# A change to a kernel

A Trainium2 kernel in raw Bass. Each change is traced through the code before it is run; then its result is given, and at the end why.

## The inputs

From the reference program:

~~~python
D_MODEL = 1024
BATCH = 1
SEQ = 256
DEPTH = 2
DEC_BATCH = 8
DEC_SEQ = 1
PAST_LEN = 2048
PAGE_SIZE = 128
N_EVEN = (DEPTH + 1) // 2
N_ODD = DEPTH // 2
MIX_WIDTH = D_MODEL
GLA_HEADS = 4
GLA_VALUE = MIX_WIDTH // 2
GLA_DV = GLA_VALUE // GLA_HEADS
GLA_DK = GLA_DV // 2
GLA_LOWRANK = 16
GATE_NORMALIZER = 16.0
GLA_CHUNK = 64
CONV_CH = MIX_WIDTH - GLA_VALUE
CONV_K = 3
IN0_WIDTHS = (GLA_HEADS * GLA_DK, GLA_HEADS * GLA_DK, GLA_VALUE, GLA_VALUE, GLA_LOWRANK,
              CONV_CH, CONV_CH, CONV_CH)
IN0_DIM = sum(IN0_WIDTHS)
S5_WIDTH = D_MODEL
S5_GROUP = 16
S5_GROUPS = S5_WIDTH // S5_GROUP
S5_STATE = 64
D_FF = 11 * 256
N_EXPERTS = 8
TOP_K = 2
D_FF_EXPERT = 7 * D_MODEL // 2
EPS = 1e-6
kernel_name = "hybrid_gla_shortconv_s5_moe_decode_step"
~~~

The reference program's inputs, by name, type and shape:

~~~text
x_prompt: float32 [1, 256, 1024]
x_sample: float32 [8, 1, 1024]
c_prompt: float32 [1, 1024]
c_sample: float32 [8, 1024]
state_gla: float32 [8, 1, 4, 64, 128]
state_conv: float32 [8, 1, 2, 512]
state_s5_re: float32 [8, 1, 64, 64]
state_s5_im: float32 [8, 1, 64, 64]
w_ada: float32 [2, 1024, 6144]
b_ada: float32 [2, 6144]
g_norm: float32 [2, 4, 1024]
w_in0: float32 [1, 1024, 3088]
w_gate_up: float32 [1, 16, 256]
b_gate_up: float32 [1, 256]
g_head_norm: float32 [1, 128]
w_conv: float32 [1, 3, 512]
w_out0: float32 [1, 1024, 1024]
w_ffn_gate: float32 [1, 1024, 2816]
w_ffn_up: float32 [1, 1024, 2816]
w_ffn_down: float32 [1, 2816, 1024]
w_in1: float32 [1, 1024, 1024]
s5_a_re: float32 [1, 64, 64]
s5_a_im: float32 [1, 64, 64]
s5_log_dt: float32 [1, 64]
s5_b_re: float32 [1, 64, 64, 16]
s5_b_im: float32 [1, 64, 64, 16]
s5_c_re: float32 [1, 64, 16, 64]
s5_c_im: float32 [1, 64, 16, 64]
s5_d: float32 [1, 64, 16]
w_glu: float32 [1, 1024, 2048]
w_router: float32 [1, 1024, 8]
w_exp_gate: float32 [1, 8, 1024, 3584]
w_exp_up: float32 [1, 8, 1024, 3584]
w_exp_down: float32 [1, 8, 3584, 1024]
~~~

## The kernel

This version passes the check below. Parts that the changes do not touch are left out, as marked.

~~~python
from contextlib import ExitStack
import numpy as np
import concourse.bass as bass
from concourse import mybir
ALU = mybir.AluOpType
ACT = mybir.ActivationFunctionType
AX = mybir.AxisListType
F32 = mybir.dt.float32
F32R = mybir.dt.float32r
I32 = mybir.dt.int32
P = 128
D = 1024
KT = D // P
# ... lines 14 to 21 left out
QUAD = 32
# ... lines 23 to 104 left out
def hybrid_trunk(nc, x_prompt, x_sample, c_prompt, c_sample, state_gla, state_conv, state_s5_re, state_s5_im,
# ... lines 106 to 109 left out
    with ExitStack() as ctx:
# ... lines 111 to 113 left out
        def sem(name):
            return ctx.enter_context(nc.semaphore(name))
        ring = [sb(f"ring{i}", [P, PIECE]) for i in range(RING)]
        with ExitStack() as plain:
            plain_hi, plain_lo = ([plain.enter_context(nc.sbuf_tensor(f"plain_{n}{i}", [P, HALF], F32)) for i in range(3)]
# ... lines 119 to 129 left out
        csT = sb("csT", [P, KT, QUAD])
# ... lines 131 to 134 left out
        ident = sb("ident", [P, P])
# ... lines 136 to 142 left out
        group_mask = sb("group_mask", [P, 2])
# ... lines 144 to 153 left out
        bank = [ctx.enter_context(nc.psum_tensor(f"bank{i}", [P, W], F32)) for i in range(8)]
# ... lines 155 to 168 left out
        def bview(ap, shape, *dims):
            for d in dims:
                ap = ap.unsqueeze(d)
            return ap.broadcast_to(shape)
# ... lines 173 to 207 left out
        b_steps = [view(5808 + 2048 * i, S5T, 4, 16) for i in range(2)]
        s_out_rows = view(5808, 4, P)
        s5_rows = view(7920, 16, P, rows=S5T)
        b_raw = view(9968, 2, W)
        c_now = view(9968, 2, S5T, 16)
        cols = view(10992, 8, S5T)
        steps_t = view(11248, CHUNKS)
        s_last = view(11312, 2, S5T)
        s_state = view(11376, 2, NS, S5T)
        s_in = view(11888, 2, NS, S5T)
        log_dt = view(12080, 4, rows=S5T)
        d_col = view(12400, S5T)
        not_first = view(12432, CHUNKS)
        hT_flat = hT[:, :, :].rearrange("p a b -> p (a b)")
        c_raw = shaped(hT_flat[:, 0:1024], (2, S5T, 16))
        s_rows = shaped(hT_flat[:, 1024:1536], (2, TP))
        s_tmp = shaped(hT_flat[:, 1536:2048], (2, NS, S5T))
        c_steps = [shaped(w[2][:, :], (S5T, 4, 16)) for w in (plain_hi, plain_lo)]
        turn_cos = shaped(fT_flat[:, 0:2048], (KT, 4, CHUNKS))
        turn_sin = shaped(sq_flat[:, 0:2048], (KT, 4, CHUNKS))
        pads, mats = plain_hi[0:2], plain_lo[0:2]
        turns, turn_tmp = (shaped(w[1][:, :], (S5T, CHUNKS)) for w in (plain_hi, plain_lo))
        b_pad = [shaped(x[:, 0:1024], (2, 4, P)) for x in pads]
        c_pad = [shaped(x[:, 1024:2048], (2, 4, P)) for x in pads]
# ... lines 232 to 237 stand in the diff
        zg_sig = view(6400, 4, T)
        x_tok = view(0, 3, D)
        def two(at, *shape):
            n = int(np.prod(shape))
            return [shaped(parts[:, at + n * i:at + n * i + n], shape) for i in range(2)]
        xg = two(0, KT, P)
        g_act = view(4096, 2, W)
        h_act = view(5120, 2, W)
        h_t = [two(2048 + 2 * W * i, W) for i in range(2)]
        y_job = view(7168, 2, W)
        pick = view(8192, 3, P)
        x_raw = view(8192, D)
        slots = view(9224, P)
        before = view(9352, P)
        logits_t = view(9480, T, rows=EXPERTS)
        lg = view(9744, 3, EXPERTS)
        sel = view(9768, 3, EXPERTS)
        ex = view(9792, 3, EXPERTS)
        comb = view(9816, 3, EXPERTS)
        slot_of = view(9840, 3, EXPERTS)
        valid = view(9864, 3)
        m_tok = view(9868, 3)
        d_tok = view(9872, 3)
        row_of = view(9876, 3, EXPERTS)
# ... lines 262 to 270 left out
        earlier = view(10344, EXPERTS, EXPERTS)
# ... lines 272 to 289 left out
        y_rows = nc.dram_tensor("y_rows", (P * (JOBS + 1), D), F32).ap()
        ring_loaded = [sem(f"ring_loaded{i}") for i in range(RING)]
        half_loaded = [sem(f"half_loaded{i}") for i in range(HALVES)]
        c_loaded, vec_loaded, x_loaded, small_loaded, s0_loaded, router_loaded = (
            sem(n) for n in ("c_loaded", "vec_loaded", "x_loaded", "small_loaded", "s0_loaded",
                             "router_loaded"))
        consts_ready, v_step, p_step, a_step, t_step = (
            sem(n) for n in ("consts_ready", "v_step", "p_step", "a_step", "t_step"))
        start_t, start_copied, cs_ready, cs_cleared = (
            sem(n) for n in ("start_t", "start_copied", "cs_ready", "cs_cleared"))
        acc_full, acc_free, row_t, mod_ready = (sem(n) for n in ("acc_full", "acc_free", "row_t", "mod_ready"))
        sq_ready, ms_ready, root_ready, scaled_ready, h_ready, x_ready, pre_ready = (
            sem(n) for n in ("sq_ready", "ms_ready", "root_ready", "scaled_ready", "h_ready", "x_ready", "pre_ready"))
        z_full, z_copied, gate_parts, b_ready, exps_ready, kd_ready, qk_ready = (
            sem(n) for n in ("z_full", "z_copied", "gate_parts", "b_ready", "exps_ready", "kd_ready", "qk_ready"))
        tok_full, tok_copied, att_full, att_masked, ds_full, s_ready = (
            sem(n) for n in ("tok_full", "tok_copied", "att_full", "att_masked", "ds_full", "s_ready"))
        spread_ready, kv_full, kv_added, mixed_o, mixed_y, conv_u = (
            sem(n) for n in ("spread_ready", "kv_full", "kv_added", "mixed_o", "mixed_y", "conv_u"))
        osq_ready, oms_ready, oroot_ready, q_split, o_sample_full = (
            sem(n) for n in ("osq_ready", "oms_ready", "oroot_ready", "q_split", "o_sample_full"))
        s5_loaded, c_raw_loaded, s5_rows_ready, exp_ready, trig_ready, s5_cols_t, s5_cols = (
            sem(n) for n in ("s5_loaded", "c_raw_loaded", "s5_rows_ready", "exp_ready", "trig_ready", "s5_cols_t",
                             "s5_cols"))
        steps_ready, c_now_ready, turns_ready, table_ready, table_saved, cos_loaded, sin_loaded, u_cleared, k_cleared, u_first, u_second = (
# ... lines 315 to 322 stand in the diff
                             "y_used", "y_moved"))
        last_copied, gelu_ready, s5_t, s5_out, glu_ready, s5_stored = (
            sem(n) for n in ("last_copied", "gelu_ready", "s5_t", "s5_out", "glu_ready", "s5_stored"))
        logits_full, logits_copied, lg_full, xt_full, xt_copied, moe_consts, lg_ready, sel_ready, pos_full, jobs_ready = (
            sem(n) for n in ("logits_full", "logits_copied", "lg_full", "xt_full", "xt_copied", "moe_consts",
                             "lg_ready", "sel_ready", "pos_full", "jobs_ready"))
        part_hi, part_lo = sem("part_hi"), sem("part_lo")
        over_ready = sem("over_ready")
        early_units_used, hi_ready, lo_ready = (sem(n) for n in ("early_units_used", "hi_ready", "lo_ready"))
        gath_full, xg_hi_ready, xg_lo_ready, gate_full, up_full, g_ready, h_act_ready, ht_full, ht_hi_ready, ht_lo_ready, down_done = (
            sem(n) for n in ("gath_full", "xg_hi_ready", "xg_lo_ready", "gate_full", "up_full", "g_ready", "h_act_ready",
                             "ht_full", "ht_hi_ready", "ht_lo_ready", "down_done"))
        y_ready, pick_ready, rows_ready, x_zeroed, x_scattered, x_raw_loaded, y_row_stored, y_last_stored = (
            sem(n) for n in ("y_ready", "pick_ready", "rows_ready", "x_zeroed", "x_scattered", "x_raw_loaded",
                             "y_row_stored", "y_last_stored"))
        y_gathered = [sem(f"y_gathered{b}") for b in range(3)]
        y_weighted, y_mixed, y_ms_ready, y_root_ready, out_ready = (
            sem(n) for n in ("y_weighted", "y_mixed", "y_ms_ready", "y_root_ready", "out_ready"))
        outs_t, outs_copied_act, outs_copied_dve, y_stored = (
            sem(n) for n in ("outs_t", "outs_copied_act", "outs_copied_dve", "y_stored"))
        hid_ready, out_done = sem("hid_ready"), sem("out_done")
        pieces, at = [], 0
        for _, k, n in PIECES:
            pieces.append((dense_rows[at:at + P * k * n].rearrange("(p k n) -> p k n", k=k, n=n), k, n))
            at += P * k * n
# ... lines 348 to 366 left out
        def place(ks, r, s):
            src = uT[QUAD * r:QUAD * r + QUAD, ks, 0:TP].rearrange("p k (c s) -> p k c s", s=4)[:, :, :, s]
            return u_in[QUAD * s:QUAD * s + QUAD, ks, r, NS:NS + CHUNKS], src
        def from_chunks(ks, r, s):
            to = hT[QUAD * r:QUAD * r + QUAD, ks, 0:TP].rearrange("p k (c s) -> p k c s", s=4)[:, :, :, s]
            return to, y_tok[QUAD * s:QUAD * s + QUAD, ks, r, :]
# ... lines 373 to 380 left out
        def split_dense_hi(act, n):
# ... lines 382 to 386 left out
            act.activation(hi, raw, ACT.Copy).then_inc(hi_ready, 1)
# ... lines 388 to 412 left out
        def split_hi(act, j, u):
            if u % 2 == 0:
                act.wait_ge(half_loaded[u // 2 % HALVES], loaded_count(j, u // 2))
            act.activation(hi_slots[u % AHEAD], raw_unit(u), ACT.Copy).then_inc(hi_ready, 1)
# ... lines 417 to 517 left out
        def _(pool):
            count = [0]
            def step(ins):
                count[0] += 1
                ins.then_inc(p_step, 1)
                pool.wait_ge(p_step, count[0])
            step(pool.memset(ident[:, :], 0.0))
            pool.affine_select(out=ident[:, :], in_=ident[:, :], compare_op=ALU.not_equal, fill=1.0, base=0,
# ... lines 526 to 528 left out
            for i in range(P // QUAD):
                step(pool.affine_select(out=fold[:, :], in_=fold[:, :], compare_op=ALU.not_equal, fill=1.0,
                                        base=-QUAD * i, pattern=[[-1, NC]], channel_multiplier=1))
# ... lines 532 to 564 left out
            def wc(j, n):
                return bview(vecB[:, 66 + 4 * j:70 + 4 * j], [P, 4, n], 2)
# ... lines 567 to 619 left out
            def pad_c(k):
                if k >= 2:
                    pool.wait_ge(y_full, k - 1)
                for i in range(2):
                    mask = (half_rows, minus_half_rows)[i]
                    ins = pool.tensor_tensor(c_pad[k % 2][:, i, :, :].rearrange("q r (s g o) -> q (r s) g o", g=2, o=16),
                                             bview(c_steps[i][:, 4 * k:4 * k + 4, :, :].rearrange("q r s o -> q (r s) o"),
                                                   [P, 16, 2, 16], 2),
                                             bview(mask[:, :], [P, 16, 2, 16], 1, 3), ALU.mult)
                ins.then_inc(c_pad_ready, 1)
# ... lines 630 to 638 left out
            for k in range(KT + 1):
                if k < KT:
                    wk = work[k % 2]
                    pool.tensor_tensor(decay[k % 2], bview(cols[:, 3, 4 * k:4 * k + 4], [P, 4, CHUNKS], 2),
                                       bview(not_first, [P, 4, CHUNKS], 1), ALU.mult)
# ... lines 644 to 711 left out
        def _(act):
# ... lines 713 to 715 left out
            def step(ins):
                count[0] += 1
                ins.then_inc(a_step, 1)
                act.wait_ge(a_step, count[0])
# ... lines 720 to 728 left out
            def evac(out, func=ACT.Copy, rows=P, n=T, **more):
# ... lines 730 to 754 left out
            def token_parts(ks):
                act.activation(h_parts[0][:, ks, :], hT[:, ks, :], ACT.Copy).then_inc(part_hi, 1)
# ... lines 757 to 768 left out
            def last_states(j):
                act.wait_ge(xre_ready, j + 1)
                act.wait_ge(xim_ready, j + 1)
                act.activation(s_last[:, :, j], xri[j % 3][:, :, TP - 1], ACT.Copy)
                act.activation(s_out[:, :, :, j], xri[j % 3][:, :, TP:T], ACT.Copy).then_inc(last_copied, 1)
# ... lines 774 to 839 left out
            act.activation(oT.rearrange("p (a g) t -> p a t g", g=2)[:, :, TP:T, :], o_samples, ACT.Copy)
# ... lines 841 to 891 left out
            ada(13)
            for t in range(KT):
                evac_f(t)
                if t == 3:
                    act.wait_ge(steps_ready, 1)
                    for i in range(2):
                        ins = act.activation(c_now[:, i, :, :], c_raw[:, i, :, :], ACT.Copy, scale=(1.0, -1.0)[i])
                    ins.then_inc(c_now_ready, 1)
                    act.wait_ge(turns_ready, 1)
                    act.activation(turn_tmp, turns, ACT.Sin, scale=TWO_PI).then_inc(table_ready, 1)
                    act.wait_ge(table_ready, 1)
                    step(act.activation(turns, turns, ACT.Abs))
                    act.activation(turns, turns, ACT.Sin, scale=-TWO_PI, bias=half_pi[:, :]).then_inc(table_ready, 1)
                if t == 5:
                    split_dense_hi(act, 38)
                    act.wait_ge(table_saved, 32)
                    split_dense_hi(act, 39)
            root()
            ada(14)
            squares_of_x(1)
            ada(15)
            root()
            affine(1, 0, 2)
            ada(16)
# ... lines 916 to 922 stand in the diff
                                             b_steps[i][:, 4 * k:4 * k + 4, :, :].rearrange("q r s i -> q (r s) i"),
                                             ACT.Copy, scale=half_rows[:, g:g + 1])
                ins.then_inc(b_pad_ready, 1)
            for t in range(KT):
                evac(uT[:, t, :])
                if t == 1:
                    split_dense_hi(act, 40)
                if t == 3:
                    split_dense_hi(act, 41)
                if t == 5:
                    act.wait_ge(acc_full, dense_halves[40][2])
                    pad_b(0)
            def b_mats(k):
                act.wait_ge(tr_full, k + 1)
# ... lines 937 to 942 stand in the diff
                if k >= 2:
                    act.wait_ge(y_full, k - 1)
                for to, at, n, step_ in ((0, 0, 4, 3), (0, 1, 1, 2), (1, 2, 1, 2), (2, 3, 1, 2), (0, 2, 2, 1), (0, 3, 1, 0)):
                    ins = act.activation(k_mat[k % 2][QUAD * to:QUAD * (to + n), :, step_, :],
                                         k_pad[k % 2][QUAD * at:QUAD * (at + n), :, :], ACT.Copy)
                ins.then_inc(k_mat_ready, 1)
            def sample_states(k):
                if k >= 2:
                    act.wait_ge(y_full, k - 1)
                for i in range(2):
                    ins = act.activation(x_in[k % 2][:, i, :, 0:NS],
                                         s_state[:, i, :, 4 * k:4 * k + 4].rearrange("q s r -> q r s"), ACT.Copy)
                ins.then_inc(xs_ready, 1)
            def last_states(k):
                act.wait_ge(xre_ready, k + 1)
                act.wait_ge(xim_ready, k + 1)
                act.activation(s_last[:, :, 4 * k:4 * k + 4], x_in[k % 2][:, :, :, NS + CHUNKS], ACT.Copy)\
                    .then_inc(last_copied, 1)
            def gelu(k):
                act.wait_ge(y_full, k + 1)
                out = bank[4][:, 0:4 * (NS + CHUNKS)].rearrange("q (r c) -> q r c", r=4)
# ... lines 964 to 974 stand in the diff
                    act.wait_ge(u_cleared, 1)
                    for s_ in range(4):
                        act.activation(*place(slice(4, 8), k + 1, s_), ACT.Copy)
                    for at, s_ in ((0, 0), (CHUNKS + NS, 3)):
                        ins = act.activation(u_in[QUAD * s_:QUAD * s_ + QUAD, 4:8, k + 1, at:at + NS],
                                             uT[QUAD * (k + 1):QUAD * (k + 1) + QUAD, 4:8, TP:T], ACT.Copy)
                    if k == 2:
                        ins.then_inc(u_second, 1)
                if k < KT:
                    sample_states(k)
                    k_mats(k)
                if k < 3:
                    ada(17 + k)
                if 1 <= k <= KT:
                    last_states(k - 1)
                if k >= 2:
                    gelu(k - 2)
                if k == KT:
                    ada(20)
                    split_dense_hi(act, 42)
            act.wait_ge(y_used, KT)
            for r in range(2):
                for s_ in range(4):
                    act.activation(*from_chunks(slice(4, 8), r, s_), ACT.Copy)
            act.activation(hT[0:QUAD, :, TP:T], y_one[0:QUAD, :, 0, :], ACT.Copy)
            act.activation(hT[QUAD:2 * QUAD, :, TP:T], y_one[0:QUAD, :, 1, :], ACT.Copy).then_inc(y_moved, 1)
            ada(21)
            act.wait_ge(c_pad_ready, KT)
# ... lines 1003 to 1007 left out
            for i in range(2):
                act.wait_ge(s5_t, i + 1)
                if i == 0:
                    act.activation(out_rows.rearrange("q a b -> q (a b)"), bank[7][0:S5T, 0:256], ACT.Copy)\
                        .then_inc(s5_out, 1)
                else:
                    act.activation(s_out_rows.rearrange("q a b -> q (a b)"), bank[4][:, :], ACT.Copy)\
# ... lines 1015 to 1032 left out
            act.activation(logits_t, bank[7][0:EXPERTS, 0:T], ACT.Copy).then_inc(logits_copied, 1)
            for n in range(6):
# ... lines 1035 to 1038 left out
                act.activation(x_tok[0:rows, n // 2, W * (n % 2):W * (n % 2) + W], bank[n % 4][0:rows, :], ACT.Copy)\
# ... lines 1040 to 1042 left out
            def xg_hi(j, half):
                act.wait_ge(gath_full, 2 * j + half + 1)
                act.activation(xg[0][:, 4 * half:4 * half + 4, :].rearrange("q a b -> q (a b)"),
                               bank[7 if half == 0 else 2][:, :], ACT.Copy).then_inc(xg_hi_ready, 1)
# ... lines 1047 to 1052 left out
            def job(j):
                def ht_hi(c):
                    act.wait_ge(ht_full, NCHK * j + c + 1)
                    act.activation(h_t[c % 2][0], bank[6][:, :], ACT.Copy).then_inc(ht_hi_ready, 1)
                for u in range(NU):
# ... lines 1058 to 1073 left out
                    if h == NH - 1:
                        act.wait_ge(y_row_stored, 16 * j + 16)
                        act.activation(y_job[:, 0, :], bank[4][:, :], ACT.Copy).then_inc(y_ready, 1)
            for_jobs(act, job)
            act.activation(act_table[:, :], half_pi[:, :], ACT.Sqrt)
            for i in range(0, 10, 2):
                act.wait_ge(outs_t, i + 1)
                to, rows = turned(i)
                act.activation(to, bank[TAIL_BANKS[i % 6]][0:rows, :], ACT.Copy).then_inc(outs_copied_act, 1)
            def weighted(b):
                rows = P if b < 2 else NS
                act.wait_ge(y_gathered[b], 32)
                act.activation(y_second[b][0:rows, :], y_second[b][0:rows, :], ACT.Copy,
# ... lines 1087 to 1102 left out
        def _(dve):
            count = [0]
            norms = [0]
            def step(ins):
                count[0] += 1
                ins.then_inc(v_step, 1)
                dve.wait_ge(v_step, count[0])
            def mod_rows(i):
# ... lines 1111 to 1114 left out
                dve.tensor_tensor(modT[l][:, 4 * j:4 * j + 4, :], rows, bview(b, [P, 4, NC], 2), ALU.add)\
                    .then_inc(mod_ready, 1)
            def coefs(l, part, which):
                g = [bview(vecB[:, (4 * l + 2 * part + j) * KT:(4 * l + 2 * part + j + 1) * KT], [P, KT, NC], 2)
# ... lines 1119 to 1130 left out
            wide_rstd = bview(rstd[:, TP:T], [P, KT, NS], 1)
# ... lines 1132 to 1208 left out
            for a in range(2):
                ins = dve.tensor_tensor(q_halves[:, a, :, :], bview(pT[:, Q + a, TP:T], [P, NS, 2], 2),
                                        bview(half_rows[:, :], [P, NS, 2], 1), ALU.mult)
# ... lines 1212 to 1225 left out
            for b in range(2):
                dve.wait_ge(att_full, b + 1)
                dve.tensor_tensor(attn[:, b, :].rearrange("p (h i) -> p h i", i=P),
                                  bank[6 + b][:, :].rearrange("p (h i) -> p h i", i=P),
                                  bview(attn_mask, [P, H, P], 1), ALU.mult).then_inc(att_masked, 1)
# ... lines 1231 to 1252 left out
            step(dve.tensor_tensor(s0, s0, bview(alpha, [P, NS, 2, P], 3), ALU.mult))
            def spread_values(h):
# ... lines 1255 to 1257 left out
                dve.tensor_tensor(spread_v[:, h % 2, :, :], bview(vs_tok[:, P * h:P * h + P], [NS, NS, P], 1),
                                  bview(ident[0:NS, 0:NS], [NS, NS, P], 2), ALU.mult).then_inc(spread_ready, 1)
# ... lines 1260 to 1306 left out
            def prepare(part):
                V = dve
                if part == 0:
                    V.wait_ge(exp_ready, 1)
                    dt = bview(log_dt[:, 2:4], [S5T, 2, 64], 2)
# ... lines 1312 to 1359 left out
            dve.tensor_reduce(group_mask[:, :], group_rows[:, :].rearrange("q (m g) -> q g m", g=2), AX.X, ALU.add)
            f = [bview(cols[:, 3 + i, :], [P, S5T, 16], 2) for i in range(2)]
# ... lines 1362 to 1369 left out
            by = [bview(cols[:, 1 + i, :], [P, S5T, 16], 2) for i in range(2)]
# ... lines 1371 to 1387 left out
            by_step = bview(steps_t, [P, S5T, CHUNKS], 1)
            def times_steps(out, n):
                return dve.tensor_tensor(out, by_step, bview(cols[:, n, :], [P, S5T, CHUNKS], 2), ALU.mult)
# ... lines 1391 to 1398 left out
            ab = [bview(cols[:, 1 + i, :], [P, NS, S5T], 1) for i in range(2)]
# ... lines 1400 to 1425 left out
            for half in range(2):
                dve.wait_ge(acc_free, TILES["in1"] + 4 * half + 4)
                ks = slice(4 * half, 4 * half + 4)
                for r in range(4 - 2 * half):
                    for s_ in range(4):
                        dve.tensor_copy(*place(ks, r, s_))
                    for at, s_ in ((0, 0), (CHUNKS + NS, 3)):
                        ins = dve.tensor_copy(u_in[QUAD * s_:QUAD * s_ + QUAD, ks, r, at:at + NS],
                                              uT[QUAD * r:QUAD * r + QUAD, ks, TP:T])
                ins.then_inc((u_first, u_second)[half], 1)
            mod_rows(16)
            def turn_back(k):
                wk, cos, sin = work[k % 2], turn_cos[:, k, :, :], turn_sin[:, k, :, :]
                re, im = (bank[1 + i][:, 0:4 * (CHUNKS + NS)].rearrange("q (r c) -> q r c", r=4) for i in range(2))
                dve.wait_ge(w_full, k + 1)
                if k == 0:
                    dve.wait_ge(cos_loaded, 16)
                    dve.wait_ge(sin_loaded, 16)
                if k >= 2:
                    dve.wait_ge(xre_ready, k - 1)
                    dve.wait_ge(xim_ready, k - 1)
                dve.tensor_tensor(wk[:, 0, :, :], cos, re[:, :, 0:CHUNKS], ALU.mult)
                dve.tensor_tensor(wk[:, 1, :, :], sin, im[:, :, 0:CHUNKS], ALU.mult)
                dve.tensor_tensor(wk[:, 2, :, :], cos, im[:, :, 0:CHUNKS], ALU.mult)
                dve.tensor_tensor(wk[:, 3, :, :], sin, re[:, :, 0:CHUNKS], ALU.mult)
                for i, x in enumerate((re, im)):
                    ins = dve.tensor_tensor(s_out[:, i, :, 4 * k:4 * k + 4].rearrange("q s r -> q r s"),
                                            s_in[:, i, :, 4 * k:4 * k + 4].rearrange("q s r -> q r s"),
                                            x[:, :, CHUNKS:CHUNKS + NS], ALU.add)
                ins.then_inc(w_used, 1)
            def lags(k):
# ... lines 1457 to 1465 stand in the diff
                                                   scalar=d_col[96:P, 4 * k + r:4 * k + r + 1], in1=last[:, r, :],
                                                   op0=ALU.mult, op1=ALU.add)
                ins.then_inc(k_pad_ready, 1)
            def scans(k):
                wk = work[k % 2]
                dve.wait_ge(w_ready, k + 1)
                for i in (0, 2):
                    flat = wk[:, i, :, :].rearrange("q r c -> q (r c)")
                    dve.tensor_tensor_scan(flat, decay[k % 2].rearrange("q r c -> q (r c)"), flat, 0.0, ALU.mult, ALU.add)\
                        .then_inc(z_ready, 1)
            def rotate_im(k):
                wk, x = work[k % 2], x_in[k % 2][:, 1, :, NS + 1:]
                dve.wait_ge(z_ready, 2 * k + 2)
                if k >= 2:
                    dve.wait_ge(y_full, k - 1)
                    dve.wait_ge(last_copied, k - 1)
                dve.tensor_tensor(x, turn_sin[:, k, :, :], wk[:, 0, :, :], ALU.mult)
                step(dve.tensor_tensor(wk[:, 3, :, :], turn_cos[:, k, :, :], wk[:, 2, :, :], ALU.mult))
                dve.tensor_tensor(x, x, wk[:, 3, :, :], ALU.add).then_inc(xim_ready, 1)
            lags(0)
# ... lines 1486 to 1496 stand in the diff
                    dve.wait_ge(y_used, 4)
                    for r in (2 * k - 14, 2 * k - 13):
                        for s_ in range(4):
                            dve.tensor_copy(*from_chunks(slice(0, 4), r, s_))
            split_dense_lo(dve, 42)
            dve.wait_ge(y_used, KT)
            for r in range(2, 4):
                for s_ in range(4):
                    dve.tensor_copy(*from_chunks(slice(4, 8), r, s_))
            for r in range(2, 4):
                ins = dve.tensor_copy(hT[QUAD * r:QUAD * r + QUAD, :, TP:T], y_one[0:QUAD, :, r, :])
            ins.then_inc(y_moved, 1)
            for k in range(KT):
                token_parts(PARTS_OF["glu"] + k, slice(k, k + 1))
            mod_rows(20)
            for n in (43, 44):
                split_dense_lo(dve, n)
            for t in range(KT):
                for n in {0: (45, 46, 47), 2: (48,), 4: (49,)}.get(t, ()):
                    split_dense_lo(dve, n)
                dve.wait_ge(acc_free, TILES["glu"] + 4 * (t // 4) + 4 + t + 1)
                dve.tensor_tensor(fT[:, t, :], fT[:, t, :], zg_sig[:, t % 4, :], ALU.mult).then_inc(glu_ready, 1)
                if t == 4:
                    mod_rows(21)
# ... lines 1521 to 1534 left out
            mine, other = bview(lg, [P, 3, EXPERTS, EXPERTS], 3), bview(lg, [P, 3, EXPERTS, EXPERTS], 2)
# ... lines 1536 to 1538 left out
            dve.tensor_tensor(ex, lg, bview(m_tok, [P, 3, EXPERTS], 2), ALU.subtract).then_inc(lg_ready, 1)
            step(dve.tensor_tensor(by_e(cmp_b), by_e(cmp_b), bview(earlier, [P, 3, EXPERTS, EXPERTS], 1), ALU.mult))
# ... lines 1541 to 1545 left out
            step(dve.tensor_tensor(sel, sel, bview(valid, [P, 3, EXPERTS], 2), ALU.mult))
# ... lines 1547 to 1550 left out
            step(dve.tensor_tensor(comb, comb, bview(d_tok, [P, 3, EXPERTS], 2), ALU.mult))
# ... lines 1552 to 1561 left out
            def rows_of_tokens():
# ... lines 1563 to 1569 left out
                step(dve.tensor_tensor(tmp24, tmp24, bview(lot_jump, [P, 3, EXPERTS], 1), ALU.mult))
                step(dve.tensor_tensor(row_of, slot_of, bview(first_row, [P, 3, EXPERTS], 1), ALU.add))
# ... lines 1572 to 1579 left out
                step(dve.tensor_tensor(tmp24, row_of, bview(row_first, [P, 3, EXPERTS], 2), ALU.is_equal))
# ... lines 1581 to 1652 left out
        def _(pe):
# ... lines 1654 to 1656 left out
            def mm(out, lhsT, rhs, start, stop):
                return pe.matmul(out, lhsT, rhs, start=start, stop=stop, skip_group_check=True)
            count = [0]
            def step(ins):
                count[0] += 1
                ins.then_inc(t_step, 1)
                pe.wait_ge(t_step, count[0])
# ... lines 1664 to 1674 left out
            def product(out, w, c, src, kts, first, last):
                for j, k in enumerate(kts):
                    ins = mm(out, w[:, j, c:c + P], src[:, k, :], first and j == 0, last and j == len(kts) - 1)
                return ins
            def ada_part(w, out, ks):
                for k in ks:
                    at = QUAD * (k % 4)
                    ins = mm(out[at:at + QUAD, :], csT[:, k, :], w[:, k, :], k < 4, k >= 4)
# ... lines 1683 to 1686 left out
            def ada_rows(i):
# ... lines 1688 to 1690 left out
                for q in range(4):
                    at = 36 * (i % 2) + NC * q
                    ins = mm(row_bank[:, at:at + NC], modrow[:, P * q:P * q + P], fold[:, :], True, True)
                ins.then_inc(row_t, 1)
            def mean_square(ks=range(KT)):
                for k in ks:
                    pe.wait_ge(sq_ready, KT * norms[0] + k + 1)
                    ins = mm(ms_bank[:, 0:T], mean_d[:, :], sq[:, k, :], k == 0, k == KT - 1)
# ... lines 1699 to 1701 left out
            def dense(tiles, product=None, squares=False, first=0):
                for t in range(first, first + tiles):
# ... lines 1704 to 1710 left out
                    for at, k in enumerate(ks):
# ... lines 1712 to 1715 left out
                        for a, b in ((0, 0), (1, 0), (0, 1)):
                            ins = mm(out, w[b][:, k, c:c + P], h_parts[a][:, k, :], at == a == b == 0,
# ... lines 1718 to 1725 left out
            for k in range(KT):
                ins = pe.transpose(bank[4][:, NC * k:NC * k + NC], crow[:, P * k:P * k + P], ident[0:NC, 0:NC])
# ... lines 1728 to 1730 left out
            for k in range(KT):
# ... lines 1732 to 1734 left out
                for b in range(2):
                    pe.transpose(out[:, P * b:P * b + P], xrow[:, b, P * k:P * k + P], ident[:, :])
                pe.transpose(out[:, TP:T], xrow[0:NS, 2, P * k:P * k + P], ident[0:NS, 0:NS]).then_inc(start_t, 1)
            ada(0)
            pe.wait_ge(vec_loaded, 16 * 6)
            pe.transpose(bank[7][:, 96:192], rawA, ident[0:96, 0:96])
            pe.transpose(bank[7][:, 192:271], rawB, ident[0:79, 0:79])
            for k in range(4):
                ins = pe.transpose(bank[7][:, 288 + 16 * k:304 + 16 * k], conv_rows[:, P * k:P * k + P],
                                   ident[0:16, 0:16])
# ... lines 1745 to 1757 left out
            for k in range(KT):
                pe.wait_ge(h_ready, k + 1)
                ins = mm(out[0:LOWRANK, 0:T], glr_w[:, k, :], hT[:, k, :], k == 0, k == KT - 1)
# ... lines 1761 to 1764 left out
            for a in range(2):
                mm(bank[6 + a][:, 0:T], gate_up_w[:, P * a:P * a + P], pT[0:LOWRANK, GLR, :], True, True)\
# ... lines 1767 to 1777 left out
            for b in range(2):
                for h in range(H):
                    ins = pe.transpose(bank[6 + b][:, P * h:P * h + P], pT[:, V + h, P * b:P * b + P], ident[:, :])
                ins.then_inc(tok_full, 1)
            for h in range(H):
                ins = pe.transpose(bank[4][0:NS, P * h:P * h + P], pT[:, V + h, TP:T], ident[:, :])
# ... lines 1784 to 1788 left out
            for a in range(2):
                ins = pe.transpose(bank[6][0:NS, P * a:P * a + P], pT[:, K_ + a, TP:T], ident[:, :])
# ... lines 1791 to 1793 left out
            for b in range(2):
                for a in range(2):
                    at = TP * b + P * a
                    ins = pe.transpose(bank[7][:, at:at + P], e_dec[:, a, P * b:P * b + P], ident[:, :])
# ... lines 1798 to 1802 left out
            for b in range(2):
                pe.wait_ge(tok_copied, 4 + b)
                for h in (0, 2, 1, 3):
                    rows, a = slice(64 * (h % 2), 64 * (h % 2) + 64), h // 2
                    cols_ = slice(P * b, P * b + P)
                    ins = mm(bank[6 + b][:, P * h:P * h + P], pT[rows, K_ + a, cols_], pT[rows, Q + a, cols_], True, True)
# ... lines 1809 to 1814 left out
            for c in range(NCH):
# ... lines 1816 to 1822 left out
                for a in range(2):
                    ins = mm(bank[(4, 6, 7, 4)[c]][:, 256 * a:256 * a + 256], kd_tok[rows, b, P * a:P * a + P],
                             v_tok[rows, b, 256 * a:256 * a + 256], True, True)
                ins.then_inc(ds_full, 1)
            def kv(n):
# ... lines 1828 to 1833 left out
                for g in range(2):
                    ins = mm(bank[(6, 7, 4, 6)[n]][64 * g:64 * g + 64, :], ks_tok[:, P * a + 64 * g:P * a + 64 * g + 64],
# ... lines 1836 to 1850 left out
            for a in range(2):
                for i in range(NS):
                    at = 2 * (NS * a + i)
                    ins = mm(bank[4][:, at:at + 2], s0[:, i, a, :], q_halves[:, a, i, :], True, True)
            ins.then_inc(o_sample_full, 1)
            ada_rows(8)
            def head_mean_square(h):
# ... lines 1858 to 1860 left out
                mm(bank[(6, 7, 4, 6)[h]][:, 0:T], ones[:, :], sq_flat[:, T * h:T * h + T], True, True).then_inc(oms_ready, 1)
            for h in range(H):
# ... lines 1863 to 1867 left out
                for b in range(2):
                    mm(out[:, P * b:P * b + P], v_tok[:, b, P * h:P * h + P], attn[:, b, P * h:P * h + P], b == 0, False)
                for c in range(1, NCH):
                    ins = mm(out[:, CH * c:CH * c + CH], s_chunk[rows, c - 1, a, :], pT[rows, Q + a, CH * c:CH * c + CH],
# ... lines 1872 to 1883 left out
            for group in GROUPS:
# ... lines 1885 to 1888 left out
                if 16 in group:
                    pe.wait_ge(s5_rows_ready, 3)
                    pe.wait_ge(c_raw_loaded, 64)
                    for i, name in enumerate(("mag", "abre", "abim", "fre", "fim", "turns", "hi", "lo")):
                        ins = pe.transpose(bank[7][:, S5T * i:S5T * i + S5T], s5_rows[:, ROWS.index(name), :],
                                           ident[0:S5T, 0:S5T])
                    ins.then_inc(s5_cols_t, 1)
                    for i in range(2):
                        for h in range(2):
                            at = 256 * i + P * h
                            ins = pe.transpose(bank[4][:, at:at + P], s_rows[:, i, P * h:P * h + P], ident[:, :])
# ... lines 1900 to 1908 left out
                    for j, out in enumerate(outs):
                        ins = product(out, w, P * j, hid, kts, half == 0, half == 1)
                        if half == 1:
                            ins.then_inc(acc_full, 1)
                if i == 0:
                    ada_rows(13)
                if i:
                    mean_square([2 * i - 2, 2 * i - 1])
            mean_square([KT - 2, KT - 1])
            ada(14)
            ada_rows(14)
            ada(15)
            mean_square()
            ada_rows(15)
            ada(16)
            dense(2, "in1")
            ada_rows(16)
            dense(KT - 2, first=2)
            def turns_of_b(k):
                pe.wait_ge(b_pad_ready, k + 1)
                if k:
                    pe.wait_ge(b_mat_ready, k)
                for i in range(2):
                    for r in range(4):
                        ins = pe.transpose(bank[6 + i][:, P * r:P * r + P], b_pad[k % 2][:, i, r, :], ident[:, :])
# ... lines 1934 to 1945 stand in the diff
                if k:
                    pe.wait_ge(w_used, k)
                n = CHUNKS + NS
                for i in range(2):
                    for r in range(4):
                        ins = mm(bank[1 + i][:, n * r:n * r + n], b_mat[k % 2][:, i, r, :], u_in[:, k, r, NS:], True, True)
                ins.then_inc(w_full, 1)
            def outputs(k):
                for ready in (c_pad_ready, k_mat_ready, xs_ready, xre_ready, xim_ready):
                    pe.wait_ge(ready, k + 1)
                if k:
                    pe.wait_ge(y_used, k)
                n = CHUNKS + NS
                for r in range(4):
                    out = bank[4][:, n * r:n * r + n]
                    mm(out, k_mat[k % 2][:, r, :, :].rearrange("q s m -> q (s m)"), u_in[:, k, r, 0:n], True, False)
                    for i in range(2):
                        ins = mm(out, c_pad[k % 2][:, i, r, :], x_in[k % 2][:, i, r, 0:n], False, i == 1)
                ins.then_inc(y_full, 1)
            pe.wait_ge(c_now_ready, 1)
            pe.wait_ge(acc_free, TILES["in1"] + KT)
# ... lines 1967 to 1980 stand in the diff
                    ada(17 + k)
                if k == KT:
                    ada(20)
            ada_rows(20)
            ada(21)
            pe.wait_ge(last_copied, KT)
            for i in range(2):
                ins = pe.transpose(bank[7][0:S5T, P * i:P * i + P], s_last[:, i, :], ident[:, :])
            ins.then_inc(s5_t, 1)
            pe.wait_ge(w_used, KT)
            pe.wait_ge(y_used, KT)
            flat = s_out.rearrange("q i s t -> q i (s t)")
            for i in range(2):
                for h in range(2):
                    ins = pe.transpose(bank[4][:, 256 * i + P * h:256 * i + P * h + P], flat[:, i, P * h:P * h + P],
                                       ident[:, :])
            ins.then_inc(s5_t, 1)
            dense(2, "glu")
            ada_rows(21)
            dense(10, first=2)
            mean_square(range(4))
            dense(4)
            mean_square(range(4, KT))
            ada(22)
# ... lines 2005 to 2010 left out
            for k in range(KT):
                pe.wait_ge(h_ready, 3 * KT + k + 1)
                ins = mm(bank[7][0:EXPERTS, 0:T], router_w[:, k, :], hT[:, k, :], k == 0, k == KT - 1)
            ins.then_inc(logits_full, 1)
            def token_rows(src, n, full, at):
                b, cols_ = n // 2, slice(P * (n // 2), min(P * (n // 2) + P, T))
                rows = cols_.stop - cols_.start
                for q in range(4):
                    ins = pe.transpose(bank[at][0:rows, P * q:P * q + P], src[:, 4 * (n % 2) + q, cols_], ident[:, :])
# ... lines 2020 to 2023 left out
            for b in range(3):
                rows = P if b < 2 else NS
                ins = pe.transpose(bank[7][0:rows, EXPERTS * b:EXPERTS * b + EXPERTS],
                                   logits_t[:, P * b:P * b + rows], ident[0:EXPERTS, 0:EXPERTS])
# ... lines 2028 to 2032 left out
            for b in range(3):
                out = bank[7][:, EXPERTS * b:EXPERTS * b + EXPERTS]
                for a in range(b + 1):
                    mm(out, (before if a == b else ones[:, :]), sel[:, a, :], a == 0, a == b)
            for a in range(3):
                ins = mm(bank[7][:, 24:32], ones[:, :], sel[:, a, :], a == 0, a == 2)
            ins.then_inc(pos_full, 1)
            def gather_first():
                pe.wait_ge(pick_ready, 1)
                for half in range(2):
                    out = bank[7 if half == 0 else 2]
                    for q in range(4):
                        for b in range(3):
                            ins = mm(out[:, P * q:P * q + P], x_tok[:, b, P * (4 * half + q):P * (4 * half + q) + P],
                                     pick[:, b, :], b == 0, b == 2)
                    ins.then_inc(gath_full, 1)
            def turn_x(j):
                pe.wait_ge(x_raw_loaded, 16 * j)
                for half in range(2):
                    out = bank[7 if half == 0 else 2]
                    for q in range(4):
                        at = P * (4 * half + q)
                        ins = pe.transpose(out[:, P * q:P * q + P], x_raw[:, at:at + P], ident[:, :])
                    ins.then_inc(gath_full, 1)
            def job(j):
                def hidden(kind, c, full):
                    out = bank[2 * (c % 2) + (kind == "up")]
                    for q in range(4):
# ... lines 2061 to 2063 left out
                        for k in range(2):
                            for a, b in ((0, 0), (1, 0), (0, 1)):
                                ins = mm(out[:, :], xg[a][:, 2 * q + k, :], w[b][:, k, :], q == k == a == b == 0,
                                         q == 3 and k == 1 and b == 1)
                        ins.then_inc(full if q == 3 else early_units_used, 1)
                def turn_h(c):
# ... lines 2070 to 2072 left out
                    for q in range(4):
                        ins = pe.transpose(bank[6][:, P * q:P * q + P], h_act[:, c % 2, P * q:P * q + P], ident[:, :])
                    ins.then_inc(ht_full, 1)
                def down(c, halves=(0, 1)):
                    pe.wait_ge(ht_lo_ready, NCHK * j + c + 1)
                    for q in (q for h in halves for q in (2 * h, 2 * h + 1)):
# ... lines 2079 to 2081 left out
                        for a, b in ((0, 0), (1, 0), (0, 1)):
                            for half in range(2):
                                ins = mm(bank[4 + half][:, :], h_t[c % 2][a][:, P * q:P * q + P],
# ... lines 2085 to 2108 left out
            for i in range(10):
# ... lines 2110 to 2112 left out
                for q in range(4):
                    k, at = 4 * (i % 2) + q, slice(P * q, P * q + P)
                    if i < 4:
                        ins = pe.transpose(out[:, at], xT[:, k, P * (i // 2):P * (i // 2) + P], ident[:, :])
                    elif i < 6:
                        ins = mm(out[:, at], coefG[3][:, k, 0:1].broadcast_to([P, P]), ident[:, :], True, True)
                    elif i < 8:
                        ins = pe.transpose(out[0:NS, at], xT[:, k, TP:T], ident[:, :])
                    else:
                        ins = pe.transpose(out[0:NS, at], coefG[3][:, k, 1:NC], ident[:, :])
# ... lines 2123 to 2129 left out
def states_laid_out(inputs):
# ... lines 2131 to 2138 left out
    out["s5_d"] = inputs["s5_d"][0].reshape(S5T, 2, 16).transpose(1, 2, 0).reshape(QUAD, S5T)
# ... lines 2140 to 2184 left out
~~~

## The check

Each version is built for the chip and then run in the instruction-level simulator with its race detector on. The run must end, and the outputs must be finite and agree with the reference within bounds. A version can fail by a data race, a semaphore race, a deadlock, NaN or inf, wrong values, a read of memory that it has not written, or a refusal by the build. The simulator fills memory that was never written with NaN and refuses most reads of bytes that still belong to an earlier tile.

## Change 1, to the kernel above

~~~diff
--- before.py
+++ after.py
@@ -232,6 +232,7 @@
         b_mat = [shaped(x[:, 0:1024], (2, 4, P)) for x in mats]
         k_mat = [shaped(x[:, 1024:1536], (4, 4, QUAD)) for x in mats]
         k_pad = [shaped(x[:, 1536:1664], (4, QUAD)) for x in mats]
+        lag_rows = [x[:, 1664:1792] for x in mats]
         work = [shaped(plain_parts[:, 1024 * i:1024 * i + 1024], (4, 4, CHUNKS)) for i in range(2)]
         x_in = [shaped(plain_parts[:, 2048 + 584 * i:2632 + 584 * i], (2, 4, CHUNKS + NS + 1)) for i in range(2)]
         decay = [shaped(plain_parts[:, 3216 + 256 * i:3472 + 256 * i], (4, CHUNKS)) for i in range(2)]
@@ -315,8 +316,8 @@
             sem(n) for n in ("steps_ready", "c_now_ready", "turns_ready", "table_ready", "table_saved",
                              "cos_loaded", "sin_loaded", "u_cleared", "k_cleared",
                              "u_first", "u_second"))
-        b_pad_ready, c_pad_ready, tr_full, b_mat_ready, k_full, k_pad_ready, k_mat_ready = (
-            sem(n) for n in ("b_pad_ready", "c_pad_ready", "tr_full", "b_mat_ready", "k_full", "k_pad_ready",
+        b_pad_ready, c_pad_ready, tr_full, b_mat_ready, lag_full, lag_copied, k_full, k_pad_ready, k_mat_ready = (
+            sem(n) for n in ("b_pad_ready", "c_pad_ready", "tr_full", "b_mat_ready", "lag_full", "lag_copied", "k_full", "k_pad_ready",
                              "k_mat_ready"))
         w_full, w_used, w_ready, z_ready, xre_ready, xim_ready, xs_ready, y_full, y_used, y_moved = (
             sem(n) for n in ("w_full", "w_used", "w_ready", "z_ready", "xre_ready", "xim_ready", "xs_ready", "y_full",
@@ -916,7 +917,7 @@
             def pad_b(k):
                 if k >= 2:
                     act.wait_ge(tr_full, k - 1)
-                    act.wait_ge(k_full, k - 1)
+                    act.wait_ge(lag_full, k - 1)
                 for i in range(2):
                     for g in range(2):
                         ins = act.activation(b_pad[k % 2][:, i, :, :].rearrange("q r (s g i) -> q (r s) g i", g=2, i=16)[:, :, g, :],
@@ -937,6 +938,11 @@
                 for i in range(2):
                     ins = act.activation(b_mat[k % 2][:, i, :, :].rearrange("q r p -> q (r p)"), bank[6 + i][:, :], ACT.Copy)
                 ins.then_inc(b_mat_ready, 1)
+            def copy_lags(k):
+                act.wait_ge(lag_full, k + 1)
+                if k >= 2:
+                    act.wait_ge(k_full, k - 1)
+                act.activation(lag_rows[k % 2], bank[3][:, 0:P], ACT.Copy).then_inc(lag_copied, 1)
             def k_mats(k):
                 act.wait_ge(k_pad_ready, k + 1)
                 act.wait_ge(k_cleared, 1)
@@ -964,11 +970,13 @@
                 act.activation(y_tok[:, k, :, :], out[:, :, NS:NS + CHUNKS], ACT.Gelu_apprx_tanh)
                 act.activation(y_one[:, k, :, :], out[:, :, 0:NS], ACT.Gelu_apprx_tanh).then_inc(y_used, 1)
             b_mats(0)
+            copy_lags(0)
             act.wait_ge(acc_full, TILES["in1"] + KT)
             pad_b(1)
             for k in range(KT + 2):
                 if k + 1 < KT:
                     b_mats(k + 1)
+                    copy_lags(k + 1)
                 if k + 2 < KT:
                     pad_b(k + 2)
                 if k in (1, 2):
@@ -1457,9 +1465,12 @@
                 dve.wait_ge(k_full, k + 1)
                 if k >= 2:
                     dve.wait_ge(k_mat_ready, k - 1)
-                step(dve.tensor_tensor(k_pad[k % 2].rearrange("q r (g o) -> q r g o", g=2),
-                                       bview(bank[3][:, 0:64].rearrange("q (r o) -> q r o", r=4), [P, 4, 2, 16], 2),
-                                       bview(group_mask[:, :], [P, 4, 2, 16], 1, 3), ALU.mult))
+                for pair in range(2):
+                    of_pair = bank[3][:, P + 64 * pair:P + 64 * pair + 64].rearrange("q (x o) -> q x o", o=16)[:, 0:4:3, :]
+                    ins = dve.tensor_tensor(k_pad[k % 2][:, 2 * pair:2 * pair + 2, :].rearrange("q r (g o) -> q r g o", g=2),
+                                            bview(of_pair, [P, 2, 2, 16], 2),
+                                            bview(group_mask[:, :], [P, 2, 2, 16], 1, 3), ALU.mult)
+                step(ins)
                 last = k_pad[k % 2][96:P, :, :]
                 for r in range(4):
                     ins = dve.scalar_tensor_tensor(out=last[:, r, :], in0=ident[96:P, 96:P],
@@ -1486,11 +1497,11 @@
             for k in range(KT + 1):
                 if k < KT:
                     turn_back(k)
-                if k + 1 < KT:
-                    lags(k + 1)
                 if k:
                     scans(k - 1)
                     rotate_im(k - 1)
+                if k + 1 < KT:
+                    lags(k + 1)
                 if 1 <= k <= 3:
                     mod_rows(16 + k)
                 if k >= KT - 1:
@@ -1934,12 +1945,18 @@
                 ins.then_inc(tr_full, 1)
             def lag_products(k):
                 if k:
+                    pe.wait_ge(lag_copied, k)
+                for i in range(2):
+                    for r in range(4):
+                        pair = c_now[:, i, 4 * k + r // 2 * 2:4 * k + r // 2 * 2 + 2, :].rearrange("q t o -> q (t o)")
+                        ins = pe.matmul(bank[3][QUAD * r:QUAD * r + QUAD, 0:P], pair, b_pad[k % 2][:, i, r, :],
+                                        start=i == 0, stop=i == 1, tile_position=(0, QUAD * r), skip_group_check=True)
+                ins.then_inc(lag_full, 1)
+            def turn_lags(k):
+                pe.wait_ge(lag_copied, k + 1)
+                if k:
                     pe.wait_ge(k_pad_ready, k)
-                for r in range(4):
-                    for i in range(2):
-                        ins = mm(bank[3][:, 16 * r:16 * r + 16], b_pad[k % 2][:, i, r, :], c_now[:, i, 4 * k + r, :],
-                                 i == 0, i == 1)
-                ins.then_inc(k_full, 1)
+                pe.transpose(bank[3][:, P:2 * P], lag_rows[k % 2], ident[:, :]).then_inc(k_full, 1)
             def chunk_sums(k):
                 pe.wait_ge(b_mat_ready, k + 1)
                 pe.wait_ge(*((u_first, 1) if k < 4 else (u_second, 2)))
@@ -1967,14 +1984,16 @@
             turns_of_b(0)
             lag_products(0)
             chunk_sums(0)
+            turn_lags(0)
             for k in range(KT + 2):
                 if k + 1 < KT:
                     turns_of_b(k + 1)
+                    lag_products(k + 1)
                 if k >= 2:
                     outputs(k - 2)
                 if k + 1 < KT:
-                    lag_products(k + 1)
                     chunk_sums(k + 1)
+                    turn_lags(k + 1)
                 if 1 <= k <= 3:
                     ada_rows(16 + k)
                 if k < 3:
~~~

### Trace

1. The diff in order.
 - Views: `lag_rows` added, columns 1664:1792 of `plain_lo[0]` and `plain_lo[1]`.
 - Semaphores: `lag_full` and `lag_copied` added.
 - ACT `pad_b`: its wait on `k_full` becomes one on `lag_full`.
 - ACT: new `copy_lags`, reading `bank[3][:, 0:P]` into `lag_rows[k % 2]`; called after `b_mats(0)` and after each `b_mats(k + 1)`.
 - DVE `lags`: two products now read `bank[3]` columns 128:256.
 - DVE loop: `lags(k + 1)` moves behind `scans` and `rotate_im`.
 - PE: `lag_products` writes `bank[3][32r:32r+32, 0:P]` and waits on `lag_copied`; new `turn_lags` writes `bank[3][:, P:2 * P]` and waits on `k_pad_ready`.
 - PE loop: `lag_products(k + 1)` moves ahead of `outputs`; `turn_lags(k + 1)` follows `chunk_sums`.

2. Is the `lag_rows` space free? `shaped(w[2][:, :], (S5T, 4, 16))` gives 2048 columns per half. In `mats`, `b_mat` takes 0:1024, `k_mat` 1024:1536 and `k_pad` 1536:1664, so 1664:1792 overlaps none of them. `turn_tmp` spans all of `plain_lo[1]`, but ACT passes `act.wait_ge(table_saved, 32)` earlier. Dense users of these slots are read by PE before `lag_full` rises. The later `split_dense_lo(dve, 42)` follows DVE's `wait_ge(k_full, k + 1)` for k=6 and 7, so the transposes have read both slots. The new view closes.

3. Do the values land correctly? For r, the stationary operand is [128, 32], two adjacent t of `c_now`; the moving one is [128, 128]. The output is 32 rows at partition 32r, 128 columns, matching `tile_position=(0, QUAD * r)`. After the transpose, the wanted 16 columns sit at 128 + 32r + 16(r%2): offsets 0, 48, 64, 112. The reader takes 64 columns per pair as four blocks and picks `[:, 0:4:3, :]`, blocks 0 and 3: offsets 0 and 48, then 64 and 112. Shapes are [P, 2, 2, 16] on both sides and only one input is PSUM. The values agree with the removed product.

4. Does `step(ins)` cover the first pair's write, which `last[:, r, :]` reads for r = 0, 1? The increment sits on the second product and DVE is a strict FIFO queue, so its completion follows the first. `rotate_im` has the same shape: a product into `x`, a stepped product, then a read of both. This closes.

5. Are the reuses of `b_pad` and `lag_rows` guarded? `pad_b(2)` waits `tr_full` 1 and `lag_full` 1, covering both PE readers of `b_pad[0]`. `copy_lags(2)` waits `k_full` 1, so the transpose has read `lag_rows[0]`. At the last trip, `copy_lags(7)` waits `k_full` 6, that of `turn_lags(5)`. Closed.

6. Can the new loops lock?
 - k=0: PE issues `turns_of_b(1)`, `lag_products(1)` (needs `lag_copied` 1 from `copy_lags(0)`), `chunk_sums(1)` (needs `w_used` 1), `turn_lags(1)` (needs `lag_copied` 2 and `k_pad_ready` 1). ACT gives `copy_lags(1)` before `k_mats(0)`; DVE gives `lags(0)` and `turn_back(0)` first.
 - k=2: `lag_products(3)` needs `lag_copied` 3, from ACT's trip 1. `outputs(0)` needs `xim_ready` 1, from DVE's trip 1, and `k_mat_ready` 1. `chunk_sums(3)` needs `w_used` 3, from `turn_back(2)`, whose `w_full` 3 came in PE's trip 1. DVE's `lags(3)` then needs `k_full` 4 and `k_mat_ready` 2, both reachable.
 - k=6 is the last trip with `k + 1 < KT`; it makes index 7 in the same way, and the later trips drain, with `ada(20)` added at k = KT. No cycle appears.

7. Is `bank[3]` still handed over between engines? It is one PSUM bank, 512 fp32 columns; both new regions, 0:128 and 128:256, are inside it. The removed form had `pe.wait_ge(k_pad_ready, k)` before any PE write of index k, so DVE had finished reading index k-1. That wait now stands only in `turn_lags`.
 Before trip k=0, PE completes `turn_lags(0)`, `k_full` = 1. DVE may then start `lags(0)`, reading columns 128:256 on all 128 partitions. PE goes on to `turns_of_b(1)`, whose waits are `b_pad_ready` 2 and `b_mat_ready` 1, and to `lag_products(1)`, whose wait is `lag_copied` 1. That count was already reached before `turn_lags(0)`. None of the three comes from DVE's `lags(0)`.
 So can PE write `bank[3]` columns 0:128 in quadrants 0 to 3 while DVE reads columns 128:192 of it? The printed waits permit it.

8. Does a later semaphore tie them indirectly? `b_pad_ready` 2 is from `pad_b(1)`, which ACT issues before any wait on `k_pad_ready`; `b_mat_ready` 1 likewise. `chunk_sums(1)`, with its DVE wait `w_used` 1, is behind `lag_products(1)`. For index 2, PE has passed `w_used` 1, which covers `lags(0)`, but not `lags(1)`, now after `turn_back(0)` on DVE. `lag_products(2)` in trip 1 again has no wait covering `lags(1)`: `b_pad_ready` 3 comes from `pad_b(2)`, ahead of `k_mats(0)` on ACT, and `b_mat_ready` 2 and `lag_copied` 2 are ACT counts from the same trip. The opening recurs.

9. Disjoint columns do not excuse it: the Trainium skill's PSUM page says a TensorE write and a VectorE read in one bank and quadrant at the same time collide even at different addresses, and asks for guarding by bank and quadrant. A second pair is open too: ACT's `copy_lags(1)` reads `bank[3]` while DVE's `lags(0)` may read it, and the same page counts reads against reads on different engines.

10. Weighing. Layout, arithmetic, buffer reuse and progress close. The unordered access is PE's `lag_products(k + 1)` against DVE's `lags(k)` in bank 3, along with ACT's copy against that read. Bytes do not overlap, so the forecast rests on the check treating the bank as the unit, as its mention of bank conflicts would imply. Expected first failure: a PSUM bank conflict around the first trip of the loop.

Verdict before the run: it fails with a data race (chance of passing: 27 in 100).

### Result

The version failed with a data race.

~~~text
PsumBankConflict: PSUM bank conflict (core 0): DVE READ(bank3) and the earlier PE WRITE(bank3) both use PSUM bank 3, partitions 0-31, and nothing orders them: the earlier instruction is PE instruction #2616 and engine DVE is only synchronized with PE instructions through #2603.
Prior Instruction I-9348 :  PE Matmult out=[dt.float32@bank3_set:[[512, 32], [1, 128]]] in=[dt.float32@plain_hi1_set+512:[[2048, 128], [1, 128]], dt.float32@arena_set+10544:[[12608, 128], [1, 32]]] start_tensor_calc=False stop_tensor_calc=True tile_size=(128, 32) tile_position=(0, 0) 
Current Instruction I-4461 : DVE TensorTensor wait:S[k_full]>=1 out=[dt.float32@plain_lo0_set+1536:[[2048, 128], [1, 64]]] in=[dt.float32@bank3_set+128:[[512, 128], [48, 2], [0, 2], [1, 16]], dt.float32@group_mask_set:[[2, 128], [0, 2], [1, 2], [0, 16]]] op=AluOpType.mult 
~~~

## Trying a fix

Step 7 found this: `I-9348`, PE #2616, is the quadrant-0 product of `lag_products(1)`, while `I-4461`, waiting for `k_full` 1, is the read in `lags(0)`, synchronized only through #2603. `lag_products(k)` must again wait for `k_pad_ready` k, which also orders step 9's ACT copy through `lag_full`.

~~~diff
--- before.py
+++ after.py
@@ -1947,4 +1947,5 @@
                 if k:
                     pe.wait_ge(lag_copied, k)
+                    pe.wait_ge(k_pad_ready, k)
                 for i in range(2):
                     for r in range(4):
~~~

Every PE write of index k now follows DVE's reads of index k-1, and `copy_lags(k)` follows them through `lag_full`. The wait could lock, since `lag_products(k + 1)` precedes `outputs(k - 2)`; but `lags(k)` needs only scans, rotations and `k_mats` of index k-2, which that output needs too. The first `lags(0)` stands before the loop. The remaining risk is a second fault in left-out lines or in the new layout. Chance of passing: 88 in 100.

The patched version passed the check.

The run confirms that this wait closes the reported pair and that its earlier place, ahead of `outputs(k - 2)`, locks nothing in the simulator; the patched version was not run on a chip. The try's "only" is too narrow: `lags(k)` also comes after `turn_back(k - 1)` and waits for `k_full` k + 1, but the PE counts behind these come from `chunk_sums(k - 1)` and `turn_lags(k)`, both in earlier trips. The patch cures the fault. It gives up the overlap of `lag_products(k + 1)` with `lags(k)` and leaves the rest of the change. The `k_pad_ready` wait in `turn_lags` is now redundant.

## Why change 1 failed

The rule that decides the case is in the message, which counts by bank and partitions, and on the Trainium skill's PSUM page: different addresses in one bank and quadrant still collide. Before the change, `pe.wait_ge(k_pad_ready, k)` stood ahead of PE's first write of the round. A chip would be harmed whenever the two overlap: that page reports an error status and wrong data for the reader.

The trace in hindsight. The forecast was right, and step 7 decided it. One remark is false: step 10 cites the check's "mention of bank conflicts", but the check as printed mentions none; the support was the PSUM page of step 9. Step 8's recurrence recounts correctly: `lag_products(2)` has no printed wait covering `lags(1)` (those of PE's `ada(17)`, in between, are left out), though only the first pair was reported. Its "now" is misplaced: `lags(1)` followed `turn_back(0)` on DVE before the change as well. Step 2's "Dense users of these slots" rests on left-out lines. The result settles step 10's doubt: the check treats the bank and partitions as the unit, disjoint columns or not. Step 9's second pair, `copy_lags(1)` against `lags(0)`, was not reported by a run. The patched version no longer has it: `copy_lags(1)` waits for `lag_full` 2, which now follows `k_pad_ready` 1.

To carry over. When a new stage shares a PSUM bank and an existing wait moves to a later instruction, check that one engine's first access of the next round is still ordered after the other engine's last access to the same bank and quadrant, even in other columns.
